# Expert weights of the mixture-of-experts stage loaded two ring slots per DMA, with matching feature orders for the normed rows and the activations

A Trainium2 kernel in raw Bass, reviewed for correctness before it was run.

## The reference

~~~python
import math, functools
import jax, jax.numpy as jnp
from jax import lax
import numpy as np
D_MODEL = 1024
BATCH = 1
SEQ = 256
DEPTH = 1
DEC_BATCH = 8
DEC_SEQ = 1
PAST_LEN = 2048
PAGE_SIZE = 128
RET_HEADS = 4
RET_DK = 128
RET_DV = 256
RET_QK_W = RET_HEADS * RET_DK
RET_V_W = RET_HEADS * RET_DV
RET_CHUNK = 128
ROPE_BASE = 10000.0
GDN_HEADS = 8
GDN_DK = 128
GDN_DV = 128
GDN_QK_W = GDN_HEADS * GDN_DK
GDN_V_W = GDN_HEADS * GDN_DV
GDN_CHUNK = 64
CONV_W = 4
CONV_CH = 2 * GDN_QK_W + GDN_V_W
IN_SPLITS = (RET_QK_W, RET_QK_W, RET_V_W, RET_V_W, CONV_CH, GDN_V_W, GDN_HEADS, GDN_HEADS, D_MODEL, D_MODEL)
IN_WIDTH = sum(IN_SPLITS)
N_EXPERTS = 32
TOP_K = 4
D_FF = D_MODEL
SWIGLU_LIMIT = 7.0
SWIGLU_ALPHA = 1.702
MOE_BLOCK = 128
NORM_EPS = 1e-6
kernel_name = "hybrid_retention_gdn_moe_step"
def rms_normalize(x):
    xf = x.astype(jnp.float32)
    return xf * lax.rsqrt(jnp.mean(xf * xf, axis=-1, keepdims=True) + NORM_EPS)
def rmsnorm(x, w):
    return (rms_normalize(x) * w.astype(jnp.float32)).astype(x.dtype)
def l2norm(x):
    return x * lax.rsqrt(jnp.sum(x * x, axis=-1, keepdims=True) + NORM_EPS)
def rotary(x, pos):
    half = x.shape[-1] // 2
    inv = 1.0 / (ROPE_BASE ** (jnp.arange(half, dtype=jnp.float32) / half))
    ang = pos.astype(jnp.float32)[:, None] * inv[None, :]
    cos = jnp.cos(ang)[None, :, None, :]
    sin = jnp.sin(ang)[None, :, None, :]
    x1, x2 = x[..., :half], x[..., half:]
    return jnp.concatenate([x1 * cos - x2 * sin, x1 * sin + x2 * cos], axis=-1)
def chunk_scan(step, s0, seqs, chunk):
    B, H, L = seqs[0].shape[:3]
    c = chunk if L % chunk == 0 else L
    n = L // c
    xs = tuple(jnp.moveaxis(a.reshape((B, H, n, c) + a.shape[3:]), 2, 0) for a in seqs)
    s, ys = lax.scan(step, s0, xs)
    ys = jnp.moveaxis(ys, 0, 2)
    return s, ys.reshape((B, H, L) + ys.shape[4:])
def retention_step(lg, S, xs):
    q, k, v = xs
    c = q.shape[2]
    idx = jnp.arange(c, dtype=jnp.float32)
    diff = idx[:, None] - idx[None, :]
    causal = diff >= 0
    dmask = jnp.where(causal[None], jnp.exp(jnp.where(causal, diff, 0.0)[None] * lg[:, None, None]), 0.0)
    inner = jnp.einsum('bhid,bhjd->bhij', q, k) * dmask[None]
    q_dec = q * jnp.exp((idx + 1.0)[None, :] * lg[:, None])[None, :, :, None]
    o = jnp.einsum('bhij,bhje->bhie', inner, v) + jnp.einsum('bhid,bhde->bhie', q_dec, S)
    k_dec = k * jnp.exp((c - 1.0 - idx)[None, :] * lg[:, None])[None, :, :, None]
    S_new = S * jnp.exp(c * lg)[None, :, None, None] + jnp.einsum('bhjd,bhje->bhde', k_dec, v)
    return S_new, o
def gdn_step(S, xs):
    q, k, v, g, beta = xs
    c = q.shape[2]
    G = jnp.cumsum(g, axis=-1)
    diff = G[..., :, None] - G[..., None, :]
    lower = jnp.tril(jnp.ones((c, c), dtype=bool))
    strict = jnp.tril(jnp.ones((c, c), dtype=bool), -1)
    decay = jnp.exp(jnp.where(lower, diff, -jnp.inf))
    kb = k * beta[..., None]
    A = jnp.einsum('bhid,bhjd->bhij', kb, k) * jnp.where(strict, decay, 0.0)
    eye = jnp.eye(c, dtype=jnp.float32)
    rhs = jnp.concatenate([v * beta[..., None], kb * jnp.exp(G)[..., None]], axis=-1)
    sol = lax.linalg.triangular_solve(A + eye, rhs, left_side=True, lower=True, unit_diagonal=True)
    u, w = sol[..., :GDN_DV], sol[..., GDN_DV:]
    v_new = u - jnp.einsum('bhik,bhkv->bhiv', w, S)
    attn = jnp.einsum('bhik,bhjk->bhij', q, k) * decay
    o = jnp.einsum('bhik,bhkv->bhiv', q * jnp.exp(G)[..., None], S) + jnp.einsum('bhij,bhjv->bhiv', attn, v_new)
    G_last = G[..., -1:]
    S_new = S * jnp.exp(G_last)[..., None] + jnp.einsum('bhik,bhiv->bhkv', k * jnp.exp(G_last - G)[..., None], v_new)
    return S_new, o
def token_mixer(h, pos, s_ret, s_gdn, s_conv, w_in, conv_w, a_log, dt_bias, gdn_norm_w,
                w_branch_a, w_branch_b, w_out):
    B, L, _ = h.shape
    dt = h.dtype
    f32 = jnp.float32
    p = h @ w_in
    split_idx = np.cumsum(IN_SPLITS)[:-1].tolist()
    q_r, k_r, v_r, g_r, qkv_g, z_g, a_g, b_g, gate_a, gate_b = jnp.split(p, split_idx, axis=-1)
    tr = lambda a: jnp.swapaxes(a, 1, 2)
    lg = jnp.log1p(-jnp.exp2(-5.0 - jnp.arange(RET_HEADS, dtype=f32)))
    q = rotary(q_r.reshape(B, L, RET_HEADS, RET_DK).astype(f32), pos)
    k = rotary(k_r.reshape(B, L, RET_HEADS, RET_DK).astype(f32), pos) * (RET_DK ** -0.5)
    v = v_r.reshape(B, L, RET_HEADS, RET_DV).astype(f32)
    s_ret_new, o = chunk_scan(functools.partial(retention_step, lg), s_ret.astype(f32),
                              (tr(q), tr(k), tr(v)), RET_CHUNK)
    o = rms_normalize(tr(o)).reshape(B, L, RET_V_W)
    o_ret = (o * jax.nn.silu(g_r.astype(f32))).astype(dt)
    xc = jnp.concatenate([s_conv.astype(dt), qkv_g], axis=1)
    acc = xc[:, 0:L].astype(f32) * conv_w[0].astype(f32)
    for i in range(1, CONV_W):
        acc = acc + xc[:, i:i + L].astype(f32) * conv_w[i].astype(f32)
    s_conv_new = xc[:, L:]
    u = jax.nn.silu(acc)
    qg, kg, vg = jnp.split(u, [GDN_QK_W, 2 * GDN_QK_W], axis=-1)
    qg = l2norm(qg.reshape(B, L, GDN_HEADS, GDN_DK)) * (GDN_DK ** -0.5)
    kg = l2norm(kg.reshape(B, L, GDN_HEADS, GDN_DK))
    vg = vg.reshape(B, L, GDN_HEADS, GDN_DV)
    g = -jnp.exp(a_log.astype(f32)) * jax.nn.softplus(a_g.astype(f32) + dt_bias.astype(f32))
    beta = jax.nn.sigmoid(b_g.astype(f32))
    s_gdn_new, og = chunk_scan(gdn_step, s_gdn.astype(f32),
                               (tr(qg), tr(kg), tr(vg), tr(g), tr(beta)), GDN_CHUNK)
    og = rms_normalize(tr(og)) * gdn_norm_w.astype(f32)
    og = og * jax.nn.silu(z_g.astype(f32).reshape(B, L, GDN_HEADS, GDN_DV))
    o_gdn = og.reshape(B, L, GDN_V_W).astype(dt)
    ya = o_ret @ w_branch_a
    yb = o_gdn @ w_branch_b
    m = jax.nn.sigmoid(gate_a) * ya + jax.nn.sigmoid(gate_b) * yb
    return m @ w_out, s_ret_new, s_gdn_new, s_conv_new
def moe_ffn(h, w_router, b_router, w_gate_up, b_gate_up, w_down, b_down):
    B, L, D = h.shape
    T = B * L
    f32 = jnp.float32
    x2 = h.reshape(T, D)
    logits = x2.astype(f32) @ w_router.astype(f32) + b_router.astype(f32)
    top_v, top_i = lax.top_k(logits, TOP_K)
    gate = jax.nn.softmax(top_v, axis=-1)
    n = T * TOP_K
    flat_e = top_i.reshape(n).astype(jnp.int32)
    flat_w = gate.reshape(n)
    flat_t = jnp.arange(n, dtype=jnp.int32) // TOP_K
    order = jnp.argsort(flat_e)
    se = flat_e[order]
    counts = jnp.bincount(flat_e, length=N_EXPERTS)
    start = jnp.cumsum(counts) - counts
    pcounts = (counts + MOE_BLOCK - 1) // MOE_BLOCK * MOE_BLOCK
    pend = jnp.cumsum(pcounts)
    pstart = pend - pcounts
    dest = pstart[se] + (jnp.arange(n, dtype=jnp.int32) - start[se])
    R = (-(-n // MOE_BLOCK) + N_EXPERTS) * MOE_BLOCK
    nb = R // MOE_BLOCK
    rows_t = jnp.full((R,), T, dtype=jnp.int32).at[dest].set(flat_t[order])
    rows_w = jnp.zeros((R,), f32).at[dest].set(flat_w[order])
    block_e = jnp.minimum(jnp.searchsorted(pend, jnp.arange(nb, dtype=jnp.int32) * MOE_BLOCK, side='right'),
                          N_EXPERTS - 1)
    xs = jnp.concatenate([x2, jnp.zeros((1, D), x2.dtype)], axis=0)[rows_t].reshape(nb, MOE_BLOCK, D)
    def expert_block(args):
        xb, e = args
        hb = (xb @ w_gate_up[e] + b_gate_up[e]).astype(f32)
        glu = jnp.minimum(hb[:, :D_FF], SWIGLU_LIMIT)
        lin = jnp.clip(hb[:, D_FF:], -SWIGLU_LIMIT, SWIGLU_LIMIT)
        act = (glu * jax.nn.sigmoid(SWIGLU_ALPHA * glu) * (lin + 1.0)).astype(xb.dtype)
        return act @ w_down[e] + b_down[e]
    ys = lax.map(expert_block, (xs, block_e))
    out = jnp.zeros((T + 1, D), f32).at[rows_t].add(ys.reshape(R, D).astype(f32) * rows_w[:, None])
    return out[:T].reshape(B, L, D).astype(h.dtype)
def decoder_layer(x, pos, s_ret, s_gdn, s_conv, attn_norm_w, w_in, conv_w, a_log, dt_bias, gdn_norm_w,
                  w_branch_a, w_branch_b, w_out, ffn_norm_w, w_router, b_router, w_gate_up, b_gate_up,
                  w_down, b_down):
    mix, sr, sg, sc = token_mixer(rmsnorm(x, attn_norm_w), pos, s_ret, s_gdn, s_conv, w_in, conv_w, a_log,
                                  dt_bias, gdn_norm_w, w_branch_a, w_branch_b, w_out)
    x = x + mix
    x = x + moe_ffn(rmsnorm(x, ffn_norm_w), w_router, b_router, w_gate_up, b_gate_up, w_down, b_down)
    return x, sr, sg, sc
def setup_inputs(seed: int = 0) -> dict:
    key = jax.random.key(seed)
    ks = jax.random.split(key, 24)
    f32 = jnp.float32
    def nrm(k, shape, scale):
        return jax.random.normal(k, shape, f32) * scale
    x_prompt = nrm(ks[0], (BATCH, SEQ, D_MODEL), 1.0)
    x_sample = nrm(ks[1], (DEC_BATCH, DEC_SEQ, D_MODEL), 1.0)
    state_ret = nrm(ks[2], (DEPTH, DEC_BATCH, RET_HEADS, RET_DK, RET_DV), RET_DK ** -0.5)
    state_gdn = nrm(ks[3], (DEPTH, DEC_BATCH, GDN_HEADS, GDN_DK, GDN_DV), GDN_DK ** -0.5)
    state_conv = nrm(ks[4], (DEPTH, DEC_BATCH, CONV_W - 1, CONV_CH), 1.0)
    attn_norm_w = 1.0 + nrm(ks[5], (DEPTH, D_MODEL), 0.02)
    w_in = nrm(ks[6], (DEPTH, D_MODEL, IN_WIDTH), D_MODEL ** -0.5)
    conv_w = nrm(ks[7], (DEPTH, CONV_W, CONV_CH), CONV_W ** -0.5)
    a_log = jnp.log(jax.random.uniform(ks[8], (DEPTH, GDN_HEADS), f32, 1.0, 16.0))
    dtv = jnp.exp(jax.random.uniform(ks[9], (DEPTH, GDN_HEADS), f32, math.log(1e-3), math.log(1e-1)))
    dt_bias = dtv + jnp.log(-jnp.expm1(-dtv))
    gdn_norm_w = 1.0 + nrm(ks[10], (DEPTH, GDN_DV), 0.02)
    w_branch_a = nrm(ks[11], (DEPTH, RET_V_W, D_MODEL), RET_V_W ** -0.5)
    w_branch_b = nrm(ks[12], (DEPTH, GDN_V_W, D_MODEL), GDN_V_W ** -0.5)
    w_out = nrm(ks[13], (DEPTH, D_MODEL, D_MODEL), D_MODEL ** -0.5)
    ffn_norm_w = 1.0 + nrm(ks[14], (DEPTH, D_MODEL), 0.02)
    w_router = nrm(ks[15], (DEPTH, D_MODEL, N_EXPERTS), D_MODEL ** -0.5)
    b_router = nrm(ks[16], (DEPTH, N_EXPERTS), 0.01)
    w_gate_up = nrm(ks[17], (DEPTH, N_EXPERTS, D_MODEL, 2 * D_FF), D_MODEL ** -0.5)
    b_gate_up = nrm(ks[18], (DEPTH, N_EXPERTS, 2 * D_FF), 0.01)
    w_down = nrm(ks[19], (DEPTH, N_EXPERTS, D_FF, D_MODEL), D_FF ** -0.5)
    b_down = nrm(ks[20], (DEPTH, N_EXPERTS, D_MODEL), 0.01)
    final_norm_w = 1.0 + nrm(ks[21], (D_MODEL,), 0.02)
    return {"x_prompt": x_prompt, "x_sample": x_sample, "state_ret": state_ret, "state_gdn": state_gdn,
            "state_conv": state_conv, "attn_norm_w": attn_norm_w, "w_in": w_in, "conv_w": conv_w,
            "a_log": a_log, "dt_bias": dt_bias, "gdn_norm_w": gdn_norm_w, "w_branch_a": w_branch_a,
            "w_branch_b": w_branch_b, "w_out": w_out, "ffn_norm_w": ffn_norm_w, "w_router": w_router,
            "b_router": b_router, "w_gate_up": w_gate_up, "b_gate_up": b_gate_up, "w_down": w_down,
            "b_down": b_down, "final_norm_w": final_norm_w}
def reference(x_prompt, x_sample, state_ret, state_gdn, state_conv, attn_norm_w, w_in, conv_w, a_log, dt_bias,
              gdn_norm_w, w_branch_a, w_branch_b, w_out, ffn_norm_w, w_router, b_router, w_gate_up, b_gate_up,
              w_down, b_down, final_norm_w):
    f32 = jnp.float32
    Bp, Lp = x_prompt.shape[0], x_prompt.shape[1]
    pos_p = jnp.arange(Lp, dtype=jnp.int32)
    pos_s = PAST_LEN + jnp.arange(x_sample.shape[1], dtype=jnp.int32)
    z_ret = jnp.zeros((Bp, RET_HEADS, RET_DK, RET_DV), f32)
    z_gdn = jnp.zeros((Bp, GDN_HEADS, GDN_DK, GDN_DV), f32)
    z_conv = jnp.zeros((Bp, CONV_W - 1, CONV_CH), x_prompt.dtype)
    xp, xs = x_prompt, x_sample
    rp, gp, cp, rs, gs, cs = [], [], [], [], [], []
    for l in range(DEPTH):
        lw = (attn_norm_w[l], w_in[l], conv_w[l], a_log[l], dt_bias[l], gdn_norm_w[l], w_branch_a[l],
              w_branch_b[l], w_out[l], ffn_norm_w[l], w_router[l], b_router[l], w_gate_up[l], b_gate_up[l],
              w_down[l], b_down[l])
        xp, a1, a2, a3 = decoder_layer(xp, pos_p, z_ret, z_gdn, z_conv, *lw)
        xs, b1, b2, b3 = decoder_layer(xs, pos_s, state_ret[l], state_gdn[l], state_conv[l], *lw)
        rp.append(a1); gp.append(a2); cp.append(a3)
        rs.append(b1); gs.append(b2); cs.append(b3)
    y_prompt = rmsnorm(xp, final_norm_w)
    y_sample = rmsnorm(xs, final_norm_w)
    ret_prompt = jnp.stack(rp).astype(state_ret.dtype)
    gdn_prompt = jnp.stack(gp).astype(state_gdn.dtype)
    conv_prompt = jnp.stack(cp).astype(state_conv.dtype)
    ret_sample = jnp.stack(rs).astype(state_ret.dtype)
    gdn_sample = jnp.stack(gs).astype(state_gdn.dtype)
    conv_sample = jnp.stack(cs).astype(state_conv.dtype)
    return (y_prompt, y_sample, ret_prompt, gdn_prompt, conv_prompt, ret_sample, gdn_sample, conv_sample)
_drawn_inputs = setup_inputs
def setup_inputs(seed=0):
    import zlib
    import numpy as np
    out = dict(_drawn_inputs(seed))
    spreads = {}
    factors = {'b_gate_up': 8.0, 'b_down': 8.0, 'final_norm_w': 2.749}
    for name, (base, spread) in spreads.items():
        noise = np.random.default_rng([zlib.crc32(name.encode()), seed]).standard_normal(out[name].shape)
        drawn = base * np.exp(spread * noise) if base else spread * noise
        out[name] = __import__('jax').numpy.asarray(drawn.astype(out[name].dtype))
    for name, factor in factors.items():
        out[name] = (out[name] * factor).astype(out[name].dtype)
    return out
~~~

## The kernel before

This version passed the check below.

Parts that the change does not touch are left out, as marked.

~~~python
from contextlib import ExitStack
import numpy as np
import concourse.bass as bass
from concourse import mybir
ALU = mybir.AluOpType
ACT = mybir.ActivationFunctionType
F32 = mybir.dt.float32
U32 = mybir.dt.uint32
I32 = mybir.dt.int32
AX = mybir.AxisListType
P = 128
D = 1024
KT = D // P
NB, PAST = 8, 2048
TOK = 256 + NB
TILES = [(0, P), (1, P), (2, NB)]
RH, RDV = 4, 256
GH = 8
CCH = 3 * GH
EPS = 1e-6
IN_W = 9232
NF = 32
WCOL = (4096, 4608, 3072, 3584, 5120, 5632, 6144, 6656, 2048, 2560, 0, 512, 1024, 1536, 7184, 7696, 8208, 8720)
BLOCKS = [8 + t if t < 8 else t - 8 if t < 16 else t for t in range(CCH)]
NBASE = 16
PW = 2048
PREG = 73728
AB = 7168
NE, TOPK, SLOTS = 32, 4, 64
NM = -(-TOK // SLOTS)
NEXTRA = (TOK * TOPK - NE) // SLOTS
CHUNKS = [("gate_up", 0, k) for k in range(KT)]
for b in range(1, NE - 1):
    CHUNKS += ([("gate_up", b, k) for k in range(4)] + [("down", b - 1, k) for k in range(2)]
               + [("gate_up", b, k) for k in range(4, 6)] + [("down", b - 1, k) for k in range(2, 4)]
               + [("gate_up", b, k) for k in range(6, 8)])
CHUNKS += [("gate_up", NE - 1, k) for k in range(KT)]
CHUNKS += [("down", b, k) for b in (NE - 2, NE - 1) for k in range(4)]
PLACE = {c: i for i, c in enumerate(CHUNKS)}
RING = 16
LOGG = [float(np.log1p(-np.exp2(np.float32(-5.0 - h)))) for h in range(RH)]
C_ID, C_INC, C_ONE, C_D4 = 0, P, 2 * P, 3 * P
C_SLOT = C_D4 + 32
C_J = C_SLOT + P
C_QV = C_J + NEXTRA
C_NEG = C_QV + NE * (NM - 1)
C_DM = C_NEG + P
C_TRIG = C_DM + RH * P
C_QDT = C_TRIG + 3 * 2 * 2 * 64
C_KD = C_QDT + RH * P
C_DIAG = C_KD + RH
C_GAM = C_DIAG + NB * NB
C_NC = C_GAM + 1
def constants():
    t = np.zeros((P, C_NC), np.float64)
    i = np.arange(P)
    row, col = i[:, None], i[None, :]
    t[:, C_ID:C_ID + P] = row == col
    t[:, C_INC:C_INC + P] = row <= col
# ... lines 60 to 67 left out
    for c, _ in TILES:
        pos = (i + P * c if c < 2 else np.full(P, PAST)).astype(np.float32)
        ang = (pos[:, None] * inv[None, :]).astype(np.float32).astype(np.float64)
        for cs, f in enumerate((np.cos, np.sin)):
# ... lines 72 to 80 left out
def build_layer(nc, d, o):
    with ExitStack() as ctx:
# ... lines 83 to 92 left out
        def sem(name):
            return ctx.enter_context(nc.semaphore(name))
        def bank(i):
            return ctx.enter_context(nc.psum_tensor(f"bank{i}", [P, 512], F32))
        wreg = base[0]
        base[0] += 96 * 1024
        wslot = [at(f"wslot{u}", wreg + 16384 * u, [P, KT, 512]) for u in range(2)]
        scr = wreg + 32768
        xtok = at("xtok", scr, [P, 3, D])
        sqx = at("sqx", scr + 12288, [P, D])
        sqx2 = at("sqx2", scr + 16384, [NB, D])
        dg = at("dg", scr + 20480, [P, 3, P])
        abp = at("abp", scr + 23104, [P, TOK])
        ut0 = wreg + 65536
        uT = at("uT", ut0, [P, CCH, TOK])
        raw = at("raw", ut0 + 25600, [P, 2, 259])
        p0 = base[0]
        Pt = new("Pt", [P, 2, PW])
        ps0 = base[0]
        base[0] = p0 + PREG
        xr0 = base[0]
        XT = new("XT", [P, KT, TOK])
        base[0] = xr0 + 12288
        ht0 = base[0]
        HT = new("HT", [P, KT, TOK])
        k0 = base[0]
        K = new("K", [P, C_NC])
# ... lines 120 to 146 left out
        GT = at("GT", p0 + 67968, [2 * GH, 2, P])
# ... lines 148 to 168 left out
        Sr = at("Sr", ps0, [P, RH, RDV])
        oq = [at(f"oq{c}", p0 + 8192 * c, [P, KT, P]) for c in range(2)]
        rr = [at(f"rr{c}", p0 + 8192 * c, [P, RH, P]) for c in range(2)]
        Ssr = [at(f"Ssr{u}", scr + 8192 * u, [P, 2, RH, RDV]) for u in range(4)]
        TU = at("TU", ps0 + 25088, [P, 2, 2, GH, 64])
# ... lines 174 to 187 left out
        oqd = at("oqd", ut0 + 32032, [P, KT, NB])
        mb = [p0 + 32768]
        def mnew(name, shape, dt=F32):
            n = 4
# ... lines 192 to 194 left out
            mb[0] += -(-n // 32) * 32
            assert mb[0] <= p0 + PREG, mb[0]
            return t
        hrow = mnew("hrow", [P, 3, D])
        Lg, gt, eq, sel, ex = [mnew(n, [P, 3, NE]) for n in ("Lg", "gt", "eq", "sel", "ex")]
        mx = mnew("mx", [P, 3, 8])
        red = mnew("red", [P, 3])
        Z = mnew("Z", [P, 3, NE])
        R0 = mnew("R0", [P, 3, NE])
        R = mnew("R", [P, 3, NM * NE])
        cnt = mnew("cnt", [1, NE])
        NX = NE * (NM - 1)
# ... lines 207 to 209 left out
        O = mnew("O", [P, 3, SLOTS])
        Ow = mnew("Ow", [P, 3, P])
        ct0 = mb[0]
        CT = mnew("CT", [P, 2 * P + 32])
        xw0 = mb[0]
        xg, glu, lin, xT = [mnew(n, [P, 512]) for n in ("xg", "glu", "lin", "xT")]
        mb[0] += 256
        XwT = at("XwT", xw0, [P, KT, TOK])
        sqt = at("sqt", p0 + 32768, [P, 2, TOK])
        lgc = at("lgc", ct0, [64, TOK])
        bgb = mnew("bgb", [P, 2, 512])
        XC = 4
        xcmp, xtmp = [at(n, xr0 + 2048 * i, [1, XC, NX]) for i, n in enumerate(("xcmp", "xtmp"))]
        WN = at("WN", xr0, [P, D])
        wr, br = at("wr", xr0 + 8448, [P, KT, NE]), at("br", xr0 + 9472, [P, NE])
        X = at("X", ht0, [P, 2, D])
        Xd, WNd, hd = [at(n, wn0 + 1024 * i, [P, 256]) for i, n in enumerate(("Xd", "WNd", "hd"))]
        bd = mnew("bd", [P, 512])
        bgu, ZT = at("bgu", xr0 + 4096, [1, 2, 2, 512]), at("ZT", ed0, [P, 2 * P + 32])
        sg, ac, acT, yb = [at(n, k0 + 4 * C_NEG + 2048 * i, [P, 512]) for i, n in enumerate(("sg", "ac", "acT", "yb"))]
        ring = [at(f"ring{k}", (wreg + 65536 + 8192 * k, wreg + 32768 + 8192 * (k - 4), p0 + 8192 * (k - 8),
                                wreg + 8192 * (k - 12))[k // 4], [P, 2 * D]) for k in range(RING)]
        B = [bank(i) for i in range(8)]
        gates_out = nc.dram_tensor("gates_out", (2, 2, GH, P), F32, kind="Internal").ap()
        base_in = nc.dram_tensor("base_in", (2 * GH, KT, NBASE, NBASE), F32, kind="Internal").ap()
        base_TU = nc.dram_tensor("base_TU", (2, 2 * GH, KT, NBASE, NBASE), F32, kind="Internal").ap()
        ident = K[:, C_ID:C_ID + P]
        ones = K[:, C_ONE:C_ONE + P]
        diag = K[:, C_DIAG:C_GAM].rearrange("p (b m) -> p b m", b=NB)
        def quad(b, n=P):
            return b[:, 0:4 * n].rearrange("p (j n) -> p j n", j=4)
        def bc(ap, n, axis=2):
            a = ap.unsqueeze(axis)
            shape = list(a.shape)
            shape[axis] = n
            return a.broadcast_to(shape)
        def half_rows(f):
            return f.rearrange("p (a n) -> p a n", a=2)
        def half(f, i):
            return f[:, 4 * i:4 * i + 4, :]
        inc = K[:, C_INC:C_INC + P]
        Tc, Uc = TU[:, 0], TU[:, 1]
        class Order:
# ... lines 253 to 257 left out
            def did(self, ins, name):
                assert self.names[self.n] == name, (self.names[self.n], name)
                self.n += 1
                ins.then_inc(self.s, 1)
            def wait(self, eng, name):
                eng.wait_ge(self.s, self.value(name))
        s_const, s_sums, s_wn, s_tables = sem("s_const"), sem("s_sums"), sem("s_wn"), sem("s_tables")
        s_x = [sem(f"s_x{c}") for c in range(3)]
# ... lines 266 to 287 left out
        MM = Order(sem("gdn_products"), ["G", "GT", "egb"] + [f"l2k{q}" for q in range(4)]
# ... lines 289 to 293 left out
        DV = Order(sem("gdn_dve"), ["GB", "kd", "D.0", "D.1", "dB.0", "dB.1"] + [f"nk{q}" for q in range(4)]
# ... lines 295 to 298 left out
        AC = Order(sem("gdn_act"), ["GT", "egb", "eG", "eGl", "eGb", "kds", "exp.0", "exp.1", "sqk"]
# ... lines 300 to 303 left out
        PL = Order(sem("gdn_pool"), ["z", "zf", "qe", "sqd"])
        RP = Order(sem("ret_products"), ["rT0", "rT1", "rT2", "rT3", "qT", "in0", "in1", "dS0", "o0", "o1", "dS1",
                                         "n0", "n1"] + [x for s in range(4) for x in (f"qS{s}", f"out{s}")]
                   + ["o4T", "nd"])
        RD = Order(sem("ret_dve"), ["inT0", "inT1", "qd", "oT0", "oT1", "S1", "z6", "g0", "g1", "S.0", "S.1", "S.2",
                                    "S.3", "o4", "gd"])
        RA = Order(sem("ret_act"), ["rT0", "rT1", "rT2", "rT3", "qT", "Sr", "sq0", "sq1", "rl0", "rl1", "rr0",
                                    "rr1", "od", "oqd", "rld", "rrd"])
        MS = Order(sem("gds_products"), ["n0.0", "n1.0", "k", "v", "n0.1", "n1.1", "kS", "qk", "o4T", "out0", "nd", "out1",
                                         "out2", "out3"])
        DS = Order(sem("gds_dve"), ["egd0", "egd", "z", "k4", "v4", "N.0", "N.1", "vn1", "vn", "o4", "S0", "S1", "zd", "S2", "S3"])
        AS = Order(sem("gds_act"), ["eg"] + [f"{x}{i}.{c}" for c in range(2) for x in ("ln", "rt") for i in range(2)]
                   + ["od", "oqd", "lnd", "rrd"])
        PS = Order(sem("gds_pool"), ["qmg", "kmg", "qkp", "vm0", "vm1"])
        s_bw = [sem(f"s_bw{u}") for u in range(2)]
        s_bt, s_mul, s_ob, s_wr = sem("s_bt"), sem("s_mul"), sem("s_ob"), sem("s_wr")
        s_mix, s_xw, s_sqt, s_lgc, s_lt, s_rt = [sem(n) for n in ("s_mix", "s_xw", "s_sqt", "s_lgc", "s_lt", "s_rt")]
        s_hr, s_hrev, s_xa, s_xaev = sem("s_hr"), sem("s_hrev"), sem("s_xa"), sem("s_xaev")
        s_fss, s_frs, s_h, s_fsum, s_xz, s_fw = [sem(n) for n in ("s_fss", "s_frs", "s_h", "s_fsum", "s_xz", "s_fw")]
        s_lg, s_ex, s_exd, s_sel, s_pos, s_tab, s_ext, s_bdn = [sem(n) for n in (
            "s_lg", "s_ex", "s_exd", "s_sel", "s_pos", "s_tab", "s_ext", "s_bdn")]
        s_last, m_bh, m_end, s_bb = [sem(n) for n in ("s_last", "m_bh", "m_end", "s_bb")]
        s_zg, s_zt, s_ztev = sem("s_zg"), sem("s_zt"), sem("s_ztev")
        m_w = [sem(f"m_w{k}") for k in range(RING)]
        m_use = sem("m_use")
        (m_bgu, m_bb, m_O, m_Ow, m_gx, m_gxev, m_tx, m_txev, m_b1, m_b2, m_glu, m_lin, m_lin2, m_sig,
         m_act, m_ta, m_taev, m_yev, m_tc, m_tcev, m_cb, m_acc) = [sem(n) for n in (
             "m_bgu", "m_bb", "m_O", "m_Ow", "m_gx", "m_gxev", "m_tx", "m_txev", "m_b1", "m_b2",
             "m_glu", "m_lin", "m_lin2", "m_sig", "m_act", "m_ta", "m_taev", "m_yev", "m_tc", "m_tcev", "m_cb", "m_acc")]
        s_fin = sem("s_fin")
        def after(eng, s, per, b, plus=0):
            if isinstance(b, int) and b * per + plus <= 0:
                return
            eng.wait_ge(s, b * per + plus)
        def arrived(eng, kind, b, k):
            if isinstance(b, int):
                i = PLACE[kind, b, k]
                eng.wait_ge(m_w[i % RING], 16 * (i // RING + 1))
                return ring[i % RING]
            i = k if kind == "gate_up" else KT + k
            after(eng, m_w[i], 16, b, 16 * (NE * 12 // RING + 1 - NE))
            return ring[i]
        def used(eng, kind, b):
            if isinstance(b, int):
                if b >= 0:
                    eng.wait_ge(m_use, PLACE[kind, b, KT - 1 if kind == "gate_up" else 3] + 1)
                return
            after(eng, m_use, 12, b, KT if kind == "gate_up" else 12)
        def extra_blocks(eng, body, many=None):
            if many is None:
                eng.wait_ge(s_ext, 2)
                many = eng.value_load(xni[0:1, 0:1], min_val=0, max_val=NEXTRA)
            with eng.If(many > 0):
                with eng.Fori(0, NEXTRA) as j:
                    with eng.If(j < many):
                        body(j, j + NE)
        def chain(eng, s):
            n = [0]
            def link(ins):
                n[0] += 1
                ins.then_inc(s, 1)
                eng.wait_ge(s, n[0])
            return link
        block = ctx.enter_context(nc.Block())
        w_in = d["w_in"][0].rearrange("(k p) n -> p k n", p=P)
        @block.sync
        def _(sp):
            for c in (0, 2, 1):
                if c < 2:
                    sp.dma_start(xtok[:, c, :], d["x_prompt"][0][P * c:P * c + P, :]).then_inc(s_x[c], 16)
                else:
                    sp.dma_start(xtok[0:NB, 2, :], d["x_sample"].rearrange("b l n -> (b l) n")).then_inc(s_x[2], 16)
            sp.dma_start(wslot[0][:, :, 0:256], w_in[:, :, WCOL[0]:WCOL[0] + 256]).then_inc(s_w0, 16)
# ... lines 377 to 397 left out
            for b in range(KT):
                rows = slice(NBASE * b, NBASE * b + NBASE)
                sp.dma_start(base_in[:, b].rearrange("c j i -> j c i"), At[rows, :, :, rows].rearrange(
                    "p c h i -> p (c h) i")).then_inc(s_e, 16)
            sp.wait_ge(s_e, 128)
            sp.dma_start(E[:, :, :], base_in.rearrange("c b j i -> (c b) j i")).then_inc(s_e, 16)
            PL.wait(sp, "z")
            for a in range(4):
                rows, first = slice(32 * a, 32 * a + NBASE), 32 * (a % 2) + NBASE
                sp.dma_start(Al[rows, :, :, first:first + NBASE].rearrange("p c h i -> p (c h) i"),
                             At[rows, :, :, 32 * a + NBASE:32 * a + 32].rearrange("p c h i -> p (c h) i")
                             ).then_inc(s_al, 16)
            sp.wait_ge(s_ct, 20)
# ... lines 411 to 415 left out
            for b in range(KT):
                rows, first = slice(NBASE * b, NBASE * b + NBASE), NBASE * (b % 4)
                sp.dma_start(TU[rows, :, :, :, first:first + NBASE].rearrange("p t c h i -> p (t c h) i"),
                             base_TU[:, :, b].rearrange("t c j i -> j (t c) i")).then_inc(s_tu, 16)
            sp.wait_ge(s_ct, 24)
# ... lines 421 to 454 left out
            RD.wait(sp, "S1")
            sp.dma_start(o[2][0, 0].rearrange("h k v -> k h v"), Sr[:, :, :]).then_inc(s_retout, 16)
            sp.wait_ge(s_fm, 24)
            load_w(17)
            for s in range(4):
                RD.wait(sp, f"S.{s}")
                sp.dma_start(o[5][0, 2 * s:2 * s + 2].rearrange("b h k v -> k (b h) v"),
                             Ssr[s][:, :, :, :].rearrange("p b h v -> p (b h) v")).then_inc(s_retout, 16)
            for r in range(5):
                if r < 2:
                    sp.wait_ge(s_fm, 28 + 4 * r)
                else:
                    sp.wait_ge(s_bt, 4 * r - 4)
                load_branch(r)
            def expert(table, e):
                if isinstance(e, int):
                    return table[0][e]
                return table[0][bass.ds(e, 1)].rearrange("a n m -> (a n) m")
            def load_chunk(kind, e, k, slot):
                if kind == "gate_up":
                    sp.dma_start(ring[slot][:, :], expert(d["w_gate_up"], e)[P * k:P * k + P, :]).then_inc(m_w[slot], 16)
                else:
                    sp.dma_start(half_rows(ring[slot][:, :]), expert(d["w_down"], e)[2 * P * k:2 * P * k + 2 * P, :].rearrange(
                        "(a p) n -> p a n", p=P)).then_inc(m_w[slot], 16)
            def load_bias(b, e):
                after(sp, m_bb, 1, b, -1)
                sp.dma_start(bgu[:, :, :, :], d["b_gate_up"][0][bass.ds(e, 1), :].rearrange(
                    "o (t g n) -> o g t n", t=2, g=2)).then_inc(m_bgu, 16)
            def load_next(first, last):
                for i in range(first, last):
                    kind, b, k = CHUNKS[i]
                    if i >= RING:
                        sp.wait_ge(m_use, i - RING + 1)
                    load_chunk(kind, b, k, i % RING)
            load_next(0, 4)
            sp.wait_ge(s_bt, 16)
            load_branch(5)
            sp.wait_ge(s_retout, 80)
            load_next(4, 12)
            sp.wait_ge(s_mix, 8)
            for j in range(4):
                sp.dma_start(bd[NE * j:NE * j + NE, :], d["b_down"][0][:, 512 * (j % 2):512 * (j % 2) + 512]).then_inc(s_bdn, 16)
            sp.wait_ge(s_bt, 20)
            load_next(12, 14)
            sp.wait_ge(s_bt, 24)
            load_next(14, 16)
            load_next(RING, len(CHUNKS))
            sp.wait_ge(s_ext, 2)
            fw = d["final_norm_w"].rearrange("(a n) -> a n", a=1)
            sp.dma_start(WN[:, :], fw.broadcast_to([P, D])).then_inc(s_wn, 16)
            for j in range(4):
                sp.dma_start(WNd[32 * j:32 * j + 32, :], fw[:, 256 * j:256 * j + 256].broadcast_to([32, 256])).then_inc(s_wn, 16)
            def extra(j, b):
                e = sp.value_load(xei[0:1, bass.ds(j, 1)], min_val=0, max_val=NE - 1)
                after(sp, m_use, 12, b)
                for k in range(KT):
                    load_chunk("gate_up", e, k, k)
                load_bias(b, e)
                for k in range(4):
                    load_chunk("down", e, k, KT + k)
            extra_blocks(sp, extra)
            sp.wait_ge(s_h, 1)
            sp.dma_start(o[0][0][P:2 * P, :], hrow[:, 1, :]).then_inc(s_fin, 16)
            sp.wait_ge(s_frs, 3)
            sp.dma_start(o[0][0][0:P, :], hrow[:, 0, :]).then_inc(s_fin, 16)
            ys = o[1].rearrange("b l n -> (b l) n")
            sp.wait_ge(s_h, 2)
            for j in range(4):
                sp.dma_start(ys[:, 256 * j:256 * j + 256], hd[32 * j:32 * j + NB, :]).then_inc(s_fin, 16)
            sp.wait_ge(s_fin, 96)
            sp.wait_ge(s_gdnout, 16)
            sp.wait_ge(s_retout, 80)
        @block.tensor
        def _(pe):
            pe.wait_ge(s_const, 16)
            for c in (0, 2, 1):
                r = TILES[c][1]
                pe.wait_ge(s_x[c], 16)
                for k in range(KT):
                    if c < 2:
                        f = 256 * (k % 2) + P * c
                        t = pe.transpose(B[2 + k // 2][:, f:f + P], xtok[:, c, P * k:P * k + P], ident)
                    else:
                        t = pe.transpose(B[6][:, NB * k:NB * k + NB], xtok[0:NB, 2, P * k:P * k + P],
                                         K[0:NB, C_ID:C_ID + NB])
                    if c == 1 and k % 2 or c == 2 and k == KT - 1:
                        t.then_inc(s_tr, 1)
            pe.wait_ge(s_cwr, 48)
# ... lines 543 to 567 left out
            def prod(lhsT, rhs):
                return lambda out, h: pe.matmul(out, lhsT(h), rhs(h), start=True, stop=True)
            def conv(first, last):
                for t in range(first, last):
                    u, m = t // 4 % 2, t % 4
                    if t == 0:
                        pe.wait_ge(s_w0, 16)
                    elif t == 2:
                        pe.wait_ge(s_w[0], 16)
                    elif m == 0:
                        pe.wait_ge(s_w[u], 16 * (t // 8 + 1))
                    pe.wait_ge(s_raw, t + 1)
# ... lines 580 to 585 left out
            def feature(n):
                u, m = n // 4 % 2, n % 4
                if m == 0:
                    pe.wait_ge(s_w[u], 16 * (n // 8 + (4 if n < 16 else 6)))
                if n >= 2:
                    pe.wait_ge(s_fev, n - 1)
# ... lines 592 to 594 left out
                t.then_inc(s_fm, 1)
            def features(first, last):
                for n in range(first, last):
                    feature(n)
# ... lines 599 to 664 left out
            def blocks(name, bank, product, sides):
# ... lines 666 to 668 left out
                MM.did(t, name)
            def out_of(bank, rows, h, cols=slice(0, 64)):
                return bank[rows, 64 * h + cols.start:64 * h + cols.stop]
            def sixteens(lhsT, rhs):
# ... lines 673 to 705 left out
            for c in range(2):
                DV.wait(pe, f"T5.{c}")
                blocks(f"Y6.{c}", B[6 + c], lambda bank, q, h: pe.matmul(
                    out_of(bank, end, h), At[top, c, h, end], Tc[top, c, h, :], start=True, stop=True), (0,))
            def turned(name, c, banks, first):
                heads(lambda i: f"{name}{i}.{c}", banks,
                      lambda out, h: pe.transpose(out, uT[:, first + h, P * c:P * c + P], ident))
# ... lines 713 to 822 left out
            features(15, 16)
            def decoding_tokens(lhsT, w, sbank, done):
                for k in range(KT):
                    for g in range(4):
                        t = pe.matmul(sbank[32 * g:32 * g + NB, 0:P], lhsT[:, k, 2 * P:TOK],
                                      w[:, k, P * g:P * g + P], start=(k == 0), stop=(k == KT - 1))
                t.then_inc(done, 1)
            def prompt_tokens(lhsT, w, banks, done):
                for c in range(2):
                    for k in range(KT):
                        t = pe.matmul(banks[c][:, :], lhsT[:, k, P * c:P * c + P], w[:, k, :],
                                      start=(k == 0), stop=(k == KT - 1))
                    t.then_inc(done, 1)
            def by_tokens(lhsT, w, banks, sbank, done):
                prompt_tokens(lhsT, w, banks, done)
                decoding_tokens(lhsT, w, sbank, done)
# ... lines 839 to 900 left out
            def decode_state(s):
# ... lines 902 to 911 left out
                RP.did(t, f"qS{s}")
                RD.wait(pe, f"S.{s - 1}" if s else "S1")
                for bb in range(2):
                    for h in range(RH):
# ... lines 916 to 977 left out
            hbanks = [B[3], B[4], B[5], B[6], B[7], B[0]]
            def to_tokens(c, g, src, bank, done):
                r = TILES[c][1]
                for j in range(4):
                    t = pe.transpose(bank[0:r, P * j:P * j + P], src[:, 4 * g + j, P * c:P * c + r], ident)
                t.then_inc(done, 1)
            def normed_rows(n):
                pe.wait_ge(s_ob, 7)
# ... lines 986 to 1040 left out
            def block_of(f, k):
                first = P * (k % 4) + 64 * (k // 4)
                return f[:, first:first + 64]
            def gate_up(b, ks=range(KT)):
                if ks[0] == 0:
                    after(pe, m_txev, 1, b, 1)
                    after(pe, m_b2, 1, b)
                for k in ks:
                    w = arrived(pe, "gate_up", b, k)
                    for part in range(2):
                        for g in range(2):
                            t = pe.matmul(B[part][64 * g:64 * g + 64, :], block_of(xT, k),
                                          w[:, D * part + 512 * g:D * part + 512 * g + 512],
                                          start=(k == 0), stop=(k == KT - 1))
                    t.then_inc(m_use, 1)
            def turn_act(b):
                after(pe, m_act, 1, b, 1)
# ... lines 1058 to 1060 left out
                t.then_inc(m_ta, 1)
            def down(b, ks=range(4), home=B[2]):
                if ks[0] == 0:
                    after(pe, m_taev, 1, b, 1)
# ... lines 1065 to 1069 left out
                for k in ks:
                    w = arrived(pe, "down", b, k)
                    for a in range(2):
                        for g in range(2):
                            t = pe.matmul(home[64 * g:64 * g + 64, :], block_of(acT, 2 * k + a),
                                          w[:, D * a + 512 * g:D * a + 512 * g + 512],
                                          start=(k == 0 and a == 0), stop=(k == 3 and a == 1))
                    t.then_inc(m_use, 1)
            def turn_c(b):
                after(pe, m_Ow, 1, b, 1)
# ... lines 1080 to 1184 left out
        def _(act):
# ... lines 1186 to 1202 left out
            for j in (2, 3):
                act.wait_ge(s_tr, j + 2)
                nc.scalar.copy(XT[:, 2 * j:2 * j + 2, 0:2 * P], B[2 + j][:, :].rearrange("p (k t) -> p k t", k=2)
                               ).then_inc(s_xt, 1)
            def raw_out(first, last):
                for t in range(first, last):
                    act.wait_ge(s_ct, t + 1)
# ... lines 1210 to 1223 left out
            nc.scalar.activation(beta[:, :, :], gts[:, :, GH:2 * GH], ACT.Sigmoid).then_inc(s_ga, 1)
            def silu(first, done):
                act.wait_ge(s_cv, done + 2)
                f = uT[:, first:first + GH, 0:2 * P]
                nc.scalar.activation(f, f, ACT.Silu).then_inc(s_silu, 1)
            def squares(first, done, name):
                act.wait_ge(s_silu, done)
                AC.did(nc.scalar.activation(sq[:, first:first + GH, :], uT[:, first:first + GH, 0:2 * P], ACT.Square), name)
            def logs(q, bank, first, name):
# ... lines 1233 to 1282 left out
            t.then_inc(s_eTev, 1)
            def features(first, last):
                for n in range(first, last):
                    act.wait_ge(s_fm, n + 1)
                    nc.scalar.activation((zT, gT, gaT, gbT)[n // KT][:, n % KT, :], B[n % 2][:, 0:TOK],
                                         ACT.Silu if n < 2 * KT else ACT.Sigmoid).then_inc(s_fev, 1)
            DV.wait(act, "nk3")
            features(0, 2)
# ... lines 1291 to 1367 left out
            for n in range(4):
# ... lines 1369 to 1372 left out
                for g in range(4):
                    h, f = (2 * u + g // 2, RDV + P * (g % 2)) if n >= 2 else (g, P * u)
                    t = nc.scalar.copy(dq[32 * h:32 * h + NB, f:f + P], B[6 + u][32 * g:32 * g + NB, 0:P])
                t.then_inc(s_pfA, 1)
# ... lines 1377 to 1419 left out
            nc.scalar.preload_act_table_set("sqrt_and_others")
            for m in range(KT):
                act.wait_ge(s_ob, m + 1)
                after(act, s_lg, 1, m - 1)
                nc.scalar.activation(sqt[:, m % 2, :], XT[:, m, :], ACT.Square).then_inc(s_sqt, 1)
            act.wait_ge(s_lg, KT)
            nc.scalar.copy(lgc[:, :], B[2][0:64, 0:TOK]).then_inc(s_lgc, 1)
            act.wait_ge(s_lt, 1)
            for first, last, r in ((0, 2, P), (2, 3, NB)):
                sums = B[1][0:r, 0:192].rearrange("p (c n) -> p c n", c=3)[:, first:last, 32:33]
                nc.scalar.activation(rs[0:r, first:last].unsqueeze(2), sums, ACT.Sqrt, bias=eps[0:r, :], scale=1.0 / D
                                     ).then_inc(s_rs, 1)
            parts = [(c, g) for c in range(3) for g in range(2)]
            hbanks = [B[3], B[4], B[5], B[6], B[7], B[0]]
            act.wait_ge(s_rt, 1)
            for n, (c, g) in enumerate(parts):
                r = TILES[c][1]
                act.wait_ge(s_hr, n + 1)
                nc.scalar.activation(hrow[0:r, c, 512 * g:512 * g + 512], hbanks[n][0:r, :], ACT.Copy,
                                     scale=rs[0:r, c:c + 1]).then_inc(s_hrev, 1)
            for n in range(4):
                c, g = parts[n]
                act.wait_ge(s_xa, n + 1)
                nc.scalar.copy(X[:, c, 512 * g:512 * g + 512], hbanks[n][:, :]).then_inc(s_xaev, 1)
            act.wait_ge(s_exd, 1)
            nc.scalar.activation(ex[:, :, :], ex[:, :, :], ACT.Exp).then_inc(s_ex, 1)
            def rows_out(b):
                after(act, m_gx, 1, b, 1)
                after(act, m_tx, 1, b)
                nc.scalar.copy(xg[:, :], B[3][:, :]).then_inc(m_gxev, 1)
            def x_out(b):
                after(act, m_tx, 1, b, 1)
                used(act, "gate_up", b - 1)
                nc.scalar.copy(xT[:, :], B[4][:, :]).then_inc(m_txev, 1)
            def sigmoid(b):
                after(act, m_glu, 1, b, 1)
                after(act, m_act, 1, b)
                nc.scalar.activation(sg[:, :], glu[:, :], ACT.Sigmoid, scale=1.702).then_inc(m_sig, 1)
            def act_out(b):
                after(act, m_ta, 1, b, 1)
                used(act, "down", b - 1)
                nc.scalar.copy(acT[:, :], B[5][:, :]).then_inc(m_taev, 1)
            def c_out(b):
# ... lines 1463 to 1465 left out
            def y_out(b, home=B[2]):
                used(act, "down", b)
                after(act, m_cb, 3, b, 3)
                nc.scalar.copy(yb[:, :], home[:, :]).then_inc(m_yev, 1)
# ... lines 1470 to 1477 left out
            for j in range(4):
                rows = slice(32 * j, 32 * j + NB)
                t = nc.scalar.copy(Xd[rows, :], B[7][rows, 0:256])
            t.then_inc(s_xaev, 1)
            act.wait_ge(s_hr, 6)
# ... lines 1483 to 1513 left out
            for c in range(2):
                nc.scalar.activation(hrow[:, c, :], X[:, c, :], ACT.Square, accum_out=ss[:, c:c + 1]).then_inc(s_fss, 1)
            nc.scalar.activation(hd[:, :], Xd[:, :], ACT.Square, accum_out=ss[:, 2:3]).then_inc(s_fss, 1)
            act.wait_ge(s_fss, 2)
# ... lines 1518 to 1520 left out
            act.wait_ge(s_fw, 3)
            nc.scalar.activation(hrow[:, 0, :], X[:, 0, :], ACT.Copy, scale=rs[:, 0:1]).then_inc(s_frs, 1)
        @block.gpsimd
        def _(pool):
# ... lines 1525 to 1592 left out
        def _(dve):
# ... lines 1594 to 1623 left out
            for k in range(KT):
                if k >= 4:
                    dve.wait_ge(s_xt, k // 2 - 1)
                v.scalar_tensor_tensor(HT[:, k, :], XT[:, k, :], nw[:, 0, k:k + 1], B[1][:, 0:TOK], ALU.mult, ALU.mult
                                       ).then_inc(s_ht, 1)
            def taps(first, last):
                for t in range(first, last):
                    dve.wait_ge(s_raw, t + 3)
# ... lines 1632 to 1634 left out
                    for j in range(1, 4):
                        dve.wait_ge(s_cvc, 3 * t + j)
                        v.scalar_tensor_tensor(acc, raw[:, t % 2, j:j + 256], cw[:, blk, j:j + 1], acc, ALU.mult, ALU.add
                                               ).then_inc(s_cvc if j < 3 else s_cv, 1)
            def l2norm(q, first, name):
                AC.wait(dve, f"r{name}{q}")
# ... lines 1641 to 2033 left out
            def scalar_of(table, r, c, i):
                if isinstance(i, int):
                    return table[0:r, c, i:i + 1]
                return table[0:r, c:c + 1, bass.ds(i, 1)].rearrange("p a n -> p (a n)")
# ... lines 2038 to 2049 left out
            def activate(b):
                used(dve, "gate_up", b)
                if isinstance(b, int) and b == 0:
                    dve.wait_ge(s_bb, 32)
                after(dve, m_bb, 1, b)
                after(dve, m_act, 1, b)
                v.tensor_tensor(glu[:, :], B[0][:, :], bgb[:, 0, :], ALU.add).then_inc(m_b1, 1)
                v.tensor_tensor(lin[:, :], B[1][:, :], bgb[:, 1, :], ALU.add).then_inc(m_b2, 1)
                after(dve, m_b1, 1, b, 1)
                v.tensor_scalar(glu[:, :], glu[:, :], 7.0, None, ALU.min).then_inc(m_glu, 1)
                after(dve, m_b2, 1, b, 1)
                v.tensor_scalar(lin[:, :], lin[:, :], 7.0, -7.0, ALU.min, ALU.max).then_inc(m_lin, 1)
                after(dve, m_lin, 1, b, 1)
                after(dve, m_glu, 1, b, 1)
                v.scalar_tensor_tensor(lin[:, :], lin[:, :], 1.0, glu[:, :], ALU.add, ALU.mult).then_inc(m_lin2, 1)
                after(dve, m_lin2, 1, b, 1)
                after(dve, m_sig, 1, b, 1)
                after(dve, m_ta, 1, b)
                v.tensor_tensor(ac[:, :], lin[:, :], sg[:, :], ALU.mult).then_inc(m_act, 1)
            homes = ((B[6], B[7]), (B[2], B[3]))
            def accumulate(n):
                for c in range(2):
                    after(dve, m_cb, 3, n, c + 1)
                    after(dve, m_acc, 3, n)
                    for g in range(2):
                        f = X[:, c, 512 * g:512 * g + 512]
                        t = v.tensor_tensor(f, f, homes[c][g][:, :], ALU.add)
                    t.then_inc(m_acc, 1)
                after(dve, m_cb, 3, n, 3)
                v.tensor_tensor(Xd[:, :], Xd[:, :], B[4][:, 0:256], ALU.add).then_inc(m_acc, 1)
            onehot(1, 1)
            activate(0)
            dve.wait_ge(s_xaev, 5)
            for b in range(1, NE):
                accumulate(b - 1)
                if b + 1 < NE:
                    onehot(b + 1, b + 1)
# ... lines 2087 to 2112 left out
            dve.wait_ge(s_fw, 3)
            v.tensor_scalar(hrow[:, 1, :], X[:, 1, :], rs[:, 1:2], None, ALU.mult).then_inc(s_h, 1)
            dve.wait_ge(s_frs, 2)
            link(v.reciprocal(rs[:, 2:3], rs[:, 2:3]))
            v.scalar_tensor_tensor(hd[:, :], Xd[:, :], rs[:, 2:3], WNd[:, :], ALU.mult, ALU.mult).then_inc(s_h, 1)
_INS = ["x_prompt", "x_sample", "state_ret", "state_gdn", "state_conv", "attn_norm_w", "w_in", "conv_w", "a_log",
        "dt_bias", "gdn_norm_w", "w_branch_a", "w_branch_b", "w_out", "ffn_norm_w", "w_router", "b_router",
        "w_gate_up", "b_gate_up", "w_down", "b_down", "final_norm_w"]
_OUTS = [(1, 256, 1024), (8, 1, 1024), (1, 1, 4, 128, 256), (1, 1, 8, 128, 128), (1, 1, 3, 3072),
         (1, 8, 4, 128, 256), (1, 8, 8, 128, 128), (1, 8, 3, 3072)]
def kernel(**inputs):
# ... lines 2124 to 2127 left out
    for name in _INS + ["consts"]:
        a = np.ascontiguousarray(constants() if name == "consts" else inputs[name])
        arrays[f"in_{name}"] = a
        d[name] = nc.dram_tensor(f"in_{name}", a.shape, mybir.dt.from_np(a.dtype), kind="ExternalInput").ap()
    for i, shape in enumerate(_OUTS):
        outs.append(nc.dram_tensor(f"out_{i}", shape, F32, kind="ExternalOutput").ap())
# ... lines 2134 to 2137 left out
~~~

## The change

The expert weight stream moves from one DMA per 1 MiB chunk to one DMA per pair of ring slots, so each partition reads one contiguous 16 KiB run of HBM and fewer semaphores guard the ring. A partition then holds consecutive weight rows (two for gate_up, four for down). The normed rows in `hrow` and the activations in `ac` are therefore written in a matching permuted feature order by the copies that already produce them. The last expert's down weights stay as single-slot loads, so the tail of the stream does not wait for a larger transfer.

~~~diff
--- before.py
+++ after.py
@@ -37,8 +37,10 @@
 CHUNKS += [("gate_up", NE - 1, k) for k in range(KT)]
 CHUNKS += [("down", b, k) for b in (NE - 2, NE - 1) for k in range(4)]
 PLACE = {c: i for i, c in enumerate(CHUNKS)}
 RING = 16
+PAIRS = RING // 2
+SINGLE = PLACE["down", NE - 1, 0]
 LOGG = [float(np.log1p(-np.exp2(np.float32(-5.0 - h)))) for h in range(RH)]
 C_ID, C_INC, C_ONE, C_D4 = 0, P, 2 * P, 3 * P
 C_SLOT = C_D4 + 32
 C_J = C_SLOT + P
@@ -228,8 +230,10 @@
         bgu, ZT = at("bgu", xr0 + 4096, [1, 2, 2, 512]), at("ZT", ed0, [P, 2 * P + 32])
         sg, ac, acT, yb = [at(n, k0 + 4 * C_NEG + 2048 * i, [P, 512]) for i, n in enumerate(("sg", "ac", "acT", "yb"))]
         ring = [at(f"ring{k}", (wreg + 65536 + 8192 * k, wreg + 32768 + 8192 * (k - 4), p0 + 8192 * (k - 8),
                                 wreg + 8192 * (k - 12))[k // 4], [P, 2 * D]) for k in range(RING)]
+        pair = [at(f"pair{k}", (wreg + 65536 + 16384 * k, wreg + 32768 + 16384 * (k - 2), p0 + 16384 * (k - 4),
+                                wreg + 16384 * (k - 6))[k // 2], [P, 4 * D]) for k in range(PAIRS)]
         B = [bank(i) for i in range(8)]
         gates_out = nc.dram_tensor("gates_out", (2, 2, GH, P), F32, kind="Internal").ap()
         base_in = nc.dram_tensor("base_in", (2 * GH, KT, NBASE, NBASE), F32, kind="Internal").ap()
         base_TU = nc.dram_tensor("base_TU", (2, 2 * GH, KT, NBASE, NBASE), F32, kind="Internal").ap()
@@ -323,9 +327,10 @@
         s_lg, s_ex, s_exd, s_sel, s_pos, s_tab, s_ext, s_bdn = [sem(n) for n in (
             "s_lg", "s_ex", "s_exd", "s_sel", "s_pos", "s_tab", "s_ext", "s_bdn")]
         s_last, m_bh, m_end, s_bb = [sem(n) for n in ("s_last", "m_bh", "m_end", "s_bb")]
         s_zg, s_zt, s_ztev = sem("s_zg"), sem("s_zt"), sem("s_ztev")
-        m_w = [sem(f"m_w{k}") for k in range(RING)]
+        m_w = [sem(f"m_w{k}") for k in range(PAIRS)]
+        m_w2 = [sem(f"m_second{k}") for k in range(2)]
         m_use = sem("m_use")
         (m_bgu, m_bb, m_O, m_Ow, m_gx, m_gxev, m_tx, m_txev, m_b1, m_b2, m_glu, m_lin, m_lin2, m_sig,
          m_act, m_ta, m_taev, m_yev, m_tc, m_tcev, m_cb, m_acc) = [sem(n) for n in (
              "m_bgu", "m_bb", "m_O", "m_Ow", "m_gx", "m_gxev", "m_tx", "m_txev", "m_b1", "m_b2",
@@ -337,13 +342,19 @@
             eng.wait_ge(s, b * per + plus)
         def arrived(eng, kind, b, k):
             if isinstance(b, int):
                 i = PLACE[kind, b, k]
-                eng.wait_ge(m_w[i % RING], 16 * (i // RING + 1))
+                if i % 2 == 0:
+                    eng.wait_ge(m_w[i // 2 % PAIRS], 16 * (i // RING + 1))
+                elif i > SINGLE:
+                    eng.wait_ge(m_w2[(i - SINGLE) // 2], 16)
                 return ring[i % RING]
             i = k if kind == "gate_up" else KT + k
-            after(eng, m_w[i], 16, b, 16 * (NE * 12 // RING + 1 - NE))
+            if i % 2 == 0:
+                after(eng, m_w[i // 2], 16, b, 16 * (NE * 12 // RING + 1 - NE))
             return ring[i]
+        def by_rows(f, a):
+            return f.rearrange("p (i n a) -> p i n a", a=a, n=P), lambda f: f.rearrange("p (i a n) -> p i n a", a=a, n=P)
         def used(eng, kind, b):
             if isinstance(b, int):
                 if b >= 0:
                     eng.wait_ge(m_use, PLACE[kind, b, KT - 1 if kind == "gate_up" else 3] + 1)
@@ -469,24 +480,30 @@
             def expert(table, e):
                 if isinstance(e, int):
                     return table[0][e]
                 return table[0][bass.ds(e, 1)].rearrange("a n m -> (a n) m")
-            def load_chunk(kind, e, k, slot):
-                if kind == "gate_up":
-                    sp.dma_start(ring[slot][:, :], expert(d["w_gate_up"], e)[P * k:P * k + P, :]).then_inc(m_w[slot], 16)
-                else:
-                    sp.dma_start(half_rows(ring[slot][:, :]), expert(d["w_down"], e)[2 * P * k:2 * P * k + 2 * P, :].rearrange(
-                        "(a p) n -> p a n", p=P)).then_inc(m_w[slot], 16)
+            def load_pair(kind, e, k, slot):
+                rows, a = (2 * P, 2) if kind == "gate_up" else (4 * P, 4)
+                sp.dma_start(pair[slot][:, :], expert(d["w_" + kind], e)[rows * k:rows * k + rows, :].rearrange(
+                    "(p a) n -> p (a n)", a=a)).then_inc(m_w[slot], 16)
+            def load_single(i):
+                kind, e, k = CHUNKS[i]
+                done = m_w2[(i - SINGLE) // 2] if i % 2 else m_w[i // 2 % PAIRS]
+                sp.dma_start(ring[i % RING][:, :], d["w_down"][0][e][2 * P * k:2 * P * k + 2 * P, :].rearrange(
+                    "(p a) n -> p (a n)", a=2)).then_inc(done, 16)
             def load_bias(b, e):
                 after(sp, m_bb, 1, b, -1)
                 sp.dma_start(bgu[:, :, :, :], d["b_gate_up"][0][bass.ds(e, 1), :].rearrange(
                     "o (t g n) -> o g t n", t=2, g=2)).then_inc(m_bgu, 16)
             def load_next(first, last):
-                for i in range(first, last):
+                for i in range(first, min(last, SINGLE), 2):
                     kind, b, k = CHUNKS[i]
                     if i >= RING:
-                        sp.wait_ge(m_use, i - RING + 1)
-                    load_chunk(kind, b, k, i % RING)
+                        sp.wait_ge(m_use, i - RING + 2)
+                    load_pair(kind, b, k // 2, i // 2 % PAIRS)
+                for i in range(SINGLE, last):
+                    sp.wait_ge(m_use, i - RING + 1)
+                    load_single(i)
             load_next(0, 4)
             sp.wait_ge(s_bt, 16)
             load_branch(5)
             sp.wait_ge(s_retout, 80)
@@ -506,13 +523,13 @@
                 sp.dma_start(WNd[32 * j:32 * j + 32, :], fw[:, 256 * j:256 * j + 256].broadcast_to([32, 256])).then_inc(s_wn, 16)
             def extra(j, b):
                 e = sp.value_load(xei[0:1, bass.ds(j, 1)], min_val=0, max_val=NE - 1)
                 after(sp, m_use, 12, b)
-                for k in range(KT):
-                    load_chunk("gate_up", e, k, k)
+                for k in range(4):
+                    load_pair("gate_up", e, k, k)
                 load_bias(b, e)
-                for k in range(4):
-                    load_chunk("down", e, k, KT + k)
+                for k in range(2):
+                    load_pair("down", e, k, 4 + k)
             extra_blocks(sp, extra)
             sp.wait_ge(s_h, 1)
             sp.dma_start(o[0][0][P:2 * P, :], hrow[:, 1, :]).then_inc(s_fin, 16)
             sp.wait_ge(s_frs, 3)
@@ -1434,9 +1451,10 @@
             act.wait_ge(s_rt, 1)
             for n, (c, g) in enumerate(parts):
                 r = TILES[c][1]
                 act.wait_ge(s_hr, n + 1)
-                nc.scalar.activation(hrow[0:r, c, 512 * g:512 * g + 512], hbanks[n][0:r, :], ACT.Copy,
+                rows, turned = by_rows(hbanks[n][0:r, :], 2)
+                nc.scalar.activation(turned(hrow[0:r, c, 512 * g:512 * g + 512]), rows, ACT.Copy,
                                      scale=rs[0:r, c:c + 1]).then_inc(s_hrev, 1)
             for n in range(4):
                 c, g = parts[n]
                 act.wait_ge(s_xa, n + 1)
@@ -2064,9 +2082,11 @@
                 v.scalar_tensor_tensor(lin[:, :], lin[:, :], 1.0, glu[:, :], ALU.add, ALU.mult).then_inc(m_lin2, 1)
                 after(dve, m_lin2, 1, b, 1)
                 after(dve, m_sig, 1, b, 1)
                 after(dve, m_ta, 1, b)
-                v.tensor_tensor(ac[:, :], lin[:, :], sg[:, :], ALU.mult).then_inc(m_act, 1)
+                a = 2 if isinstance(b, int) and b == NE - 1 else 4
+                rows, turned = by_rows(lin[:, :], a)
+                v.tensor_tensor(turned(ac[:, :]), rows, by_rows(sg[:, :], a)[0], ALU.mult).then_inc(m_act, 1)
             homes = ((B[6], B[7]), (B[2], B[3]))
             def accumulate(n):
                 for c in range(2):
                     after(dve, m_cb, 3, n, c + 1)
~~~

## The check

The check is the build for the chip, then a run in the instruction-level simulator with its race detector on. The run must end, and the outputs must be finite and agree with the reference within bounds. The ways it can end:

A. it passes
B. a data race: two accesses to the same memory (SBUF, PSUM or DRAM) that nothing orders, a PSUM bank conflict among them
C. a semaphore race: a wait that different increments can meet, or an increment or clear that is not ordered with a wait and can change what the wait sees
D. deadlock or hang: instructions wait on each other for ever, whether the build finds the cycle, the simulator stops, or the run times out
E. NaN or inf turns up in an output or on the way
F. wrong values: finite, but they differ from the reference by more than the check allows
G. a read of memory that was never written or still holds another tile's data, or an access out of bounds
H. the build refuses the kernel: no space, an operand or instruction that the hardware rules do not allow, or a check of the builder such as low-precision accumulation
I. the chip stops the program with an error

## The review, before the run

**Layout, gate_up (largest risk).** `load_pair` with `"(p a) n -> p (a n)"`, a=2, puts row 256k'+2p+q into ring slot 2k'+q.
- `turned(hrow[...])` stores feature 512g+256i+2n+q at column 512g+256i+128q+n.
- After the transpose, `block_of(xT, 4g+2i+q)` holds that feature on partition n. With k' = 2g+i this is exactly the row in the slot.
- All six (c, g) parts go through the changed loop. The extra blocks use the same a=2.
- `hrow` is later only scratch and output staging for the final norm, and is rewritten there in natural order.

**Layout, down.** With a=4, row 512k'+4p+q lies at pair column 1024q. Chunk k=2k'+h, sub-row a, reads q=2h+a, which is block 4k'+q.
- `ac` with a=4 (i=1) puts feature 512g+4n+q at column 128q+n, so block 4g+q matches.
- For `b == NE - 1`, a=2 gives block 4g+2i+q the feature 256(2g+i)+2n+q. `load_single` loads row 256k+2p+a with k=2g+i, so these agree.
- Extra blocks have a non-int `b`, take a=4, and load with `load_pair("down", ...)`.
- `glu`, `lin` and `bgb` stay in natural order until the last multiply, so the bias is right. Down's output columns are not permuted.

**Pair alignment.** `CHUNKS` is built from runs of 8, 4, 2, 2, 2, 2 and 4, so every pair starts at an even index and holds k, k+1 of one kind. There are 384 chunks and `SINGLE` is 380. The calls (0,4), (4,12), (12,14), (14,16), (16,384) are all even, and the single loop is empty except in the last call.

**Addresses.** `pair[k]` covers `ring[2k]` and `ring[2k+1]` in all four regions. Pairs 4 and 5 end at p0+32768, where `hrow` begins. The first sixteen slots keep the gates they had before.

**Arrival counts.** `m_w[6]` gets pairs 12, 28, ..., 364 (23 increments of 16), then single 380, making 384. The wait for 380 is 16*(23+1) = 384.
- `m_w[7]` is the same with 366 and 382.
- Odd singles 381 and 383 use `m_w2[0]` and `m_w2[1]`, each waited at 16.
- Other odd chunks need no wait, because the tensor engine waited for the even half earlier in program order, and one DMA wrote both.
- For extras, b=32 waits 16*(32-7) = 400, one increment past 384, on `m_w[0..5]`.

**Reuse while in flight.** A pair waits `m_use >= i - RING + 2`, so chunks i-16 and i-15 are both done. A single waits i-15, which covers its own slot. The next increment of each `m_w` comes only after the tensor engine has passed the previous wait, so no wait can be met by two different increments. Extras wait 12*b.

**Deadlock.** Loading pair i needs use of chunk i-15, which the tensor engine consumes before it needs chunk i. No cycle.

**Build rules.** The new views have at most three free dimensions. The Trainium skill's page on DVE scalar operands and state describes the tensor_tensor form as three 3-D patterns. Its SBUF page keeps the partition count apart from the step pairs, so [P, 2, 128, 2] fits. Shapes of outputs and inputs agree, (a n) merges contiguously on the DRAM side, and semaphore use falls from 16 to 10.

**Uninitialised bytes, hazards.** The permutations cover every column of `ac` and of each `hrow` slice. `m_act` and `s_hrev` still follow the full write. PSUM banks are unchanged.

**Numerics.** Only the order of summation inside fp32 contractions changes, and the routing logits do not come from `hrow`.

**Least trusted.** The last expert's a=2 branch, since lines that call `activate`, `down` and `turn_act` for block 31 are left out. The special case agrees with `load_single` as shown.

A 89%, B 2%, C 1%, D 1%, E 0.5%, F 3.5%, G 0.5%, H 2%, I 0.5%

Forecast: A

## The result

The version read memory that it had not written, or went out of bounds.

~~~text
RuntimeError: Attempt to read data for sbuf tensor ring0_194 (id: 151) accessed memory that's potentially conflicting with
  - pair0_210 (line 87, 
~~~

## The repair

A later version passed the same check. Against the failing version:

~~~diff
--- before.py
+++ after.py
@@ -223,22 +223,21 @@
         XC = 4
         xcmp, xtmp = [at(n, xr0 + 2048 * i, [1, XC, NX]) for i, n in enumerate(("xcmp", "xtmp"))]
         WN = at("WN", xr0, [P, D])
         wr, br = at("wr", xr0 + 8448, [P, KT, NE]), at("br", xr0 + 9472, [P, NE])
         X = at("X", ht0, [P, 2, D])
         Xd, WNd, hd = [at(n, wn0 + 1024 * i, [P, 256]) for i, n in enumerate(("Xd", "WNd", "hd"))]
         bd = mnew("bd", [P, 512])
         bgu, ZT = at("bgu", xr0 + 4096, [1, 2, 2, 512]), at("ZT", ed0, [P, 2 * P + 32])
         sg, ac, acT, yb = [at(n, k0 + 4 * C_NEG + 2048 * i, [P, 512]) for i, n in enumerate(("sg", "ac", "acT", "yb"))]
-        ring = [at(f"ring{k}", (wreg + 65536 + 8192 * k, wreg + 32768 + 8192 * (k - 4), p0 + 8192 * (k - 8),
-                                wreg + 8192 * (k - 12))[k // 4], [P, 2 * D]) for k in range(RING)]
         pair = [at(f"pair{k}", (wreg + 65536 + 16384 * k, wreg + 32768 + 16384 * (k - 2), p0 + 16384 * (k - 4),
                                 wreg + 16384 * (k - 6))[k // 2], [P, 4 * D]) for k in range(PAIRS)]
+        ring = [pair[k // 2][:, 2 * D * (k % 2):2 * D * (k % 2) + 2 * D] for k in range(RING)]
         B = [bank(i) for i in range(8)]
         gates_out = nc.dram_tensor("gates_out", (2, 2, GH, P), F32, kind="Internal").ap()
         base_in = nc.dram_tensor("base_in", (2 * GH, KT, NBASE, NBASE), F32, kind="Internal").ap()
         base_TU = nc.dram_tensor("base_TU", (2, 2 * GH, KT, NBASE, NBASE), F32, kind="Internal").ap()
         ident = K[:, C_ID:C_ID + P]
         ones = K[:, C_ONE:C_ONE + P]
         diag = K[:, C_DIAG:C_GAM].rearrange("p (b m) -> p b m", b=NB)
         def quad(b, n=P):
             return b[:, 0:4 * n].rearrange("p (j n) -> p j n", j=4)
~~~

## Why

**The fault.** The change adds a second list of tensors over the ring's bytes. `ring` stays as sixteen tensors of its own, each made by `at(f"ring{k}", ...)` with shape `[P, 2 * D]`. `pair` is eight more, made by `at(f"pair{k}", ...)` with shape `[P, 4 * D]` at the same addresses.

`pair[0]` starts at `wreg + 65536` and is 16384 bytes long per partition. `ring[0]` starts at the same byte and `ring[1]` 8192 bytes later. The other regions pair up in the same way.

The stream is then written under one name and read under the other:

- The writer is `sp.dma_start(pair[slot][:, :], ...)` in `load_pair`.
- The reader is the tensor engine in `gate_up` and `down`, through `w = arrived(pe, ...)`, which ends in `return ring[i % RING]` or `return ring[i]`.

The simulator records which tensor the bytes belong to and here refuses the read through a different tensor.

**How the message comes about.** `load_next(0, 4)` sends chunk 0 with `load_pair("gate_up", 0, 0, 0)`, so the bytes at `wreg + 65536` now belong to `pair0`. `PLACE["gate_up", 0, 0]` is 0, so `gate_up` for block 0 waits for `m_w[0]` to reach 16, gets `ring[0]` and multiplies by a slice of it.

No instruction has written anything through `ring0`. The tool therefore says that a read of `ring0_194` meets `pair0_210`. The numbers fit the construction order: the sixteen ring tensors, `ring0` the first of them, are made just before `pair0`, and 194 + 16 = 210.

This is neither a missing wait nor a missing write. The data had landed, and it was the intended data. Only the tail chunks, from `SINGLE` on, are both written (in `load_single`) and read through `ring`. The run stopped long before them.

**Why the version before passed.** There `load_chunk` wrote `ring[slot]` and the products read `ring[i % RING]`, the same tensor. The ring did lie over older tensors such as `uT`, but each ring tensor was written through its own name before it was read.

**The repair.** The line that matters is `ring = [pair[k // 2][:, 2 * D * (k % 2):2 * D * (k % 2) + 2 * D] for k in range(RING)]`. A ring slot is now a slice of its pair tensor, so writer and reader name the same tensor. `load_single`, which still writes `ring[i % RING][:, :]`, writes part of the pair as well.

Deleting the old `ring` lines is the other half of the same step. The two `pair` lines are unchanged; they only stand earlier, since `ring` now needs them.

No address, wait, semaphore count, shape or instruction order differs. `2 * D` fp32 elements are 8192 bytes, so slot k lies where it lay before. The repair corrects what the program declares about its memory and leaves the data movement alone. The repaired version passes with the permuted feature orders, pair loads, tail loads and counts untouched, so none of those was at fault in this check.

**Not settled.** The message is cut off after `(line 87,` and does not name the reading instruction. That it is the first `gate_up` product follows from the code, since chunk 0 is the first use of that slot. Whether later reads, odd slots or the extra blocks would have been refused too was not run.

## On a chip

Probably no harm on a chip: the two tensors name the same bytes, the wait on `m_w` still comes before the read, and the Trainium skill's SBUF page describes an operand as a start address with steps and counts, with nothing in it for a tensor's name. The passing repair uses the same addresses and waits, which supports this, but no run on a chip is shown.

## The review in hindsight

The review wrote: "`pair[k]` covers `ring[2k]` and `ring[2k+1]` in all four regions." The arithmetic was right. It took equal addresses as proof that data written through `pair` may be read through `ring`, and did not ask which tensor the checker would hold as owner of the bytes.

The paragraph on uninitialised bytes and hazards then spoke of the columns of `ac` and `hrow`, two semaphores and the PSUM banks, and not of the ring. It never listed who writes `ring0` by name. That list is short: before chunk 380, no line shown writes any `ring` tensor, yet `arrived` returns one for every gate_up and down product. That alone points to G, which was given 0.5%.

The code also shows the safer pattern. It names two parts of one buffer by slicing in `Tc, Uc = TU[:, 0], TU[:, 1]`.

The checks of layout, pair alignment, arrival counts and reuse were sound, and the repaired version passes with all of those lines unchanged.

## What to carry to other kernels

When a change gives a buffer a second tensor at the same address, follow each read back to its write by tensor name as well as by address. This simulator can refuse a read through one tensor of bytes last written through another, even when addresses, waits and data are right. If data must be written in large pieces and read in small ones, allocate one tensor and take the pieces as slices of it.
